# Two-layer conditioned transformer trunk with bidirectional chunked delta-rule scan and attention

A Trainium2 kernel in Tile, and a series of changes to it. Each change is traced through the code, then its result is given.

The kernel is written as Python generator threads that an `Order` object steps by a virtual clock, so the order in which the threads are resumed is the order in which instructions are emitted. `Event` waits put a reader's emission behind its writer's, and `Sem` tokens keep the number of open tiles of a tag within its slots; semaphores on the chip are derived from the emitted order. Weights stream through `wraw`, are split into a high and a low float32r part on ACT and the Vector engine, and enter three matmuls each in `mm3`. Each layer runs a feed-forward block, a mixer and a second feed-forward block, every one modulated by vectors that `ada` computes from `c`. In the mixer, `invert` builds a 64 by 64 triangular inverse per head and chunk by doubling block sizes, and `scan` applies it while carrying the state from chunk to chunk.

## The inputs

The reference program's inputs, by name, type and shape:

~~~text
x: float32 [1, 256, 1024]
c: float32 [1, 1024]
positions: int32 [1, 256]
ada_w: float32 [2, 1024, 9216]
ada_b: float32 [2, 9216]
norm_gains: float32 [2, 3, 1024]
ffn_wi: float32 [2, 2, 1024, 5632]
ffn_wo: float32 [2, 2, 2816, 1024]
w_in: float32 [2, 1024, 8064]
rpb: float32 [2, 8, 15, 31]
mu_rkv: float32 [2, 2, 3, 512]
mu_w: float32 [2, 2, 64]
mu_a: float32 [2, 2, 64]
w0: float32 [2, 2, 512]
w_up: float32 [2, 2, 64, 512]
a0: float32 [2, 2, 512]
a_up: float32 [2, 2, 64, 512]
g_up: float32 [2, 128, 512]
k_k: float32 [2, 512]
k_a: float32 [2, 512]
r_k: float32 [2, 8, 64]
gn_w: float32 [2, 512]
gn_b: float32 [2, 512]
w_branch: float32 [2, 3, 512, 1024]
w_out: float32 [2, 1024, 1024]
final_norm: float32 [1024]
~~~

## The kernel

This version passes the check below. Parts that the changes do not touch are left out, as marked.

~~~python
import math
import numpy as np
import concourse.bass as bass
import concourse.tile as tile
from concourse import mybir
from concourse._compat import with_exitstack
F32 = mybir.dt.float32
F32R = mybir.dt.float32r
I32 = mybir.dt.int32
U8 = mybir.dt.uint8
AF = mybir.ActivationFunctionType
OP = mybir.AluOpType
L, D, S, H, HD, W = 2, 1024, 256, 8, 64, 512
KT = D // 128
FF = 2816
NJ = FF // 128
KAPPA = 0.6065306597126334
RMS_EPS, GN_EPS = 1e-6, 64e-5
BIG = 1e30
TWO_PI_PARTS = (6.28125, 0.0019350051879882812, 3.0199159819e-07)
ROUND = 12582912.0
NBIG, NB8, NZ = 17, 4, 8
NRAW, NSPL, NADA, NPM = 3, 3, 2, 2
class Event:
    def __init__(self):
        self.t = None
class Sem:
    def __init__(self, n):
        self.n, self.t = n, 0.0
class Thread:
    def __init__(self, gen, prio, t):
        self.gen, self.prio, self.t, self.req = gen, prio, t, None
class Order:
    def __init__(self):
        self.threads, self.free, self.cur, self.n = [], {}, None, 0
    def spawn(self, gen, prio):
        t = Thread(gen, prio, self.cur.t if self.cur else 0.0)
        self.threads.append(t)
        self.step(t)
    def set(self, ev):
        ev.t = self.cur.t
    def release(self, sem, n=1):
        sem.n += n
        sem.t = max(sem.t, self.cur.t)
    def step(self, th):
        old, self.cur = self.cur, th
        try:
            th.req = next(th.gen)
        except StopIteration:
            self.threads.remove(th)
        self.cur = old
    def start(self, th):
        kind, a, b, _ = th.req
        if kind == "on":
            if isinstance(a, tuple):
                return min(max(th.t, self.free.get(e, 0.0)) for e in a)
            return max(th.t, self.free.get(a, 0.0))
        if kind == "wait":
            return None if a.t is None else max(th.t, a.t)
        return None if a.n < b else th.t
    def run(self):
        while self.threads:
            best = None
            for th in self.threads:
                t = self.start(th)
                if t is not None and (best is None or (t, th.prio) < best[:2]):
                    best = (t, th.prio, th)
            if best is None:
                raise RuntimeError("no thread can go on: " + ", ".join(
                    f"{th.gen.__name__}:{th.req[0]}:{getattr(th.req[1], 'n', '')}" for th in self.threads))
            t, _, th = best
            kind, a, b, lat = th.req
            if kind == "on":
                if isinstance(a, tuple):
                    i = min(range(len(a)), key=lambda q: max(th.t, self.free.get(a[q], 0.0)) + b[q])
                    a, b = a[i], b[i]
                    th.pick = a
                t = max(th.t, self.free.get(a, 0.0))
                self.free[a] = t + b
                th.t = t + b + lat
            elif kind == "wait":
                th.t = t
            else:
                a.n -= b
                th.t = max(t, a.t if a.n == 0 else 0.0)
            self.step(th)
def on(eng, dur, lat=0.25):
    return ("on", eng, dur, lat)
def wait(ev):
    return ("wait", ev, 0, 0)
def take(sem, n=1):
    return ("take", sem, n, 0)
def vec_t(n):
    return 0.07 + 1.04e-3 * n
def vec2_t(n):
    return 0.08 + 0.53e-3 * n
def act_t(n):
    return 0.1 + 0.83e-3 * n
@with_exitstack
def trunk(ctx, tc, A, out, dbg=lambda *a: None):
    nc = tc.nc
    V, S_, P = nc.vector, nc.scalar, nc.tensor
    const = ctx.enter_context(tc.tile_pool(name="const", bufs=1))
    wp = ctx.enter_context(tc.tile_pool(name="wp", bufs=2))
    act = ctx.enter_context(tc.tile_pool(name="act", bufs=1))
    tmp = ctx.enter_context(tc.tile_pool(name="tmp", bufs=2))
    ps = ctx.enter_context(tc.tile_pool(name="ps", bufs=1, space=bass.MemoryType.PSUM))
    ctx.enter_context(tc.manual_schedule())
    od = Order()
    s_raw, s_spl, s_ada = Sem(NRAW), Sem(NSPL), Sem(NADA)
    s_pm, s_px, s_big = Sem(NPM), Sem(8 - NPM), Sem(NBIG)
    s_b8, s_z = Sem(NB8), Sem(NZ)
    def pmain():
        return ps.tile([128, 2, 256], F32, name="pmain", tag="pmain", bufs=NPM)
    def paux(name, shape=(128, 512)):
        return ps.tile(list(shape), F32, name=name, tag="paux", bufs=8 - NPM)
    def big(name, shape=(128, 4, S), dt=F32):
        return act.tile(list(shape), dt, name=name, tag="b4", bufs=NBIG)
    def big8(name, shape, dt=F32):
        return act.tile(list(shape), dt, name=name, tag="b8", bufs=NB8)
    def small(name):
        return tmp.tile([128, S], F32, name=name, tag="z1", bufs=NZ)
    def free_big(n=1):
        od.release(s_big, n)
    def cload(key, shape, dt=F32, eng=nc.scalar):
        t = const.tile(list(shape), dt, name="c_" + key)
        eng.dma_start(t, A[key])
        return t
    xT = act.tile([128, KT, S], F32, name="xT")
    csb = const.tile([128, D], F32, name="csb")
    nc.sync.dma_start(csb, bass.AP(tensor=A["c"].tensor, offset=A["c"].offset, ap=[[0, 128], [1, D]]))
    for q in range(2):
        nc.scalar.dma_start(xT[:, 4 * q:4 * q + 4], A["xT"][:, 4 * q:4 * q + 4])
    gains = cload("gains", [128, 3 * L + 1, KT])
    ada_b = cload("ada_b", [128, L, 72])
    ident = cload("ident", [128, 128])
    cen = cload("cen", [128, 128])
    sel = cload("sel", [128, 2, 32])
# ... lines 139 to 143 left out
    posb = const.tile([128, S], I32, name="posb")
    nc.scalar.dma_start(posb, bass.AP(tensor=A["pos"].tensor, offset=A["pos"].offset, ap=[[0, 128], [1, S]]))
    ones = const.tile([128, 128], F32, name="ones")
    V.memset(ones, 1.0)
    eps_r = const.tile([128, 1], F32, name="eps_r")
    V.memset(eps_r, RMS_EPS)
    eps_g = const.tile([128, 1], F32, name="eps_g")
    V.memset(eps_g, GN_EPS)
    th0 = act.tile([128, D], F32, name="th0", tag="b4", bufs=NBIG)
    S_.activation(th0, csb, AF.Tanh, scale=0.5)
    V.scalar_tensor_tensor(csb, th0, 1.0, csb, op0=OP.add, op1=OP.mult)
    cosT = const.tile([128, S], F32, name="cosT")
    sinT = const.tile([128, S], F32, name="sinT")
    lvl = const.tile([128, 6, 2, 64], U8, name="lvl")
    bsel = const.tile([128, 2, 4, 128], F32R, name="bsel")
    eye2 = const.tile([128, 4, 64], F32, name="eye2")
    def late_consts():
        yield take(s_big, 2)
        for key, dst in (("lvl", lvl), ("bsel", bsel)):
            t = big("cst", tuple(dst.shape))
            nc.scalar.dma_start(t, A[key])
            yield on("DVE", 1.1)
            V.tensor_copy(dst, t)
        for s in range(2):
            yield on("DVE", 0.2)
            hs = slice(64 * s, 64 * s + 64)
            V.tensor_copy(eye2[hs], ident[hs, hs][:, None, :].to_broadcast([64, 4, 64]))
        free_big(2)
        yield take(s_z, 2)
        a, b = small("ra"), small("rb")
        yield on("DVE", 3.0)
        V.tensor_copy(a, posb)
        V.tensor_scalar(a, a, rope[:, 0:1], None, op0=OP.mult)
        V.tensor_scalar(b, a, 1.0 / (2.0 * math.pi), None, op0=OP.mult)
        V.tensor_scalar(b, b, ROUND, None, op0=OP.add)
        V.tensor_scalar(b, b, ROUND, None, op0=OP.subtract)
        for c in TWO_PI_PARTS:
            V.scalar_tensor_tensor(a, b, -c, a, op0=OP.mult, op1=OP.add)
        V.tensor_scalar(a, a, math.pi, -math.pi, op0=OP.min, op1=OP.max)
        S_.activation(sinT, a, AF.Sin)
        V.tensor_scalar(sinT, sinT, rope[:, 1:2], None, op0=OP.mult)
        V.tensor_scalar(b, a, -1.0, None, op0=OP.mult)
        V.tensor_tensor(a, a, b, op=OP.max)
        V.tensor_scalar(a, a, -1.0, math.pi / 2, op0=OP.mult, op1=OP.add)
        S_.activation(cosT, a, AF.Sin)
        V.tensor_scalar(cosT, cosT, rope[:, 2:3], rope[:, 3:4], op0=OP.mult, op1=OP.add)
        od.release(s_z, 2)
    blocks = []
    for l in range(L):
        def ff(f):
            return [(A["ffn_wi"][l, f, j], 2) for j in range(NJ)] + [(A["ffn_wo"][l, f, j], 2) for j in range(11)]
# ... lines 195 to 205 left out
    def weights():
        for i, h in halves:
            yield take(s_raw)
            raw = wp.tile([128, 1024], F32, name="wraw", bufs=NRAW)
            yield on("SP", 1.4, 2.0)
            nc.sync.dma_start(raw, blocks[i][0][:, h * 1024:(h + 1) * 1024])
            raws[i, h].raw = raw
            od.set(raws[i, h])
    def weights_hi():
        for q in halves:
            yield wait(raws[q])
            yield take(s_spl)
            hi = wp.tile([128, 1024], F32R, name="whi", bufs=NSPL)
            lo = wp.tile([128, 1024], F32R, name="wlo", bufs=NSPL)
            yield on("ACT", 0.95)
            S_.copy(hi, raws[q].raw)
            ready[q] = (hi, lo)
            od.set(his[q])
    def weights_lo():
        for q in halves:
            yield wait(his[q])
            hi, lo = ready[q]
            yield on("DVE", 1.14)
            V.tensor_tensor(lo, raws[q].raw, hi, op=OP.subtract)
            od.release(s_raw)
            od.set(avail[q])
    class Tiles:
        def __init__(self):
            self.i, self.h, self.r, self.cur = 0, 0, 0, None
        def next(self):
            if self.cur is None:
                yield wait(avail[self.i, self.h])
                self.cur = ready.pop((self.i, self.h))
            o = self.r * 128
            self.last = (self.cur[0][:, o:o + 128], self.cur[1][:, o:o + 128])
            self.r += 1
        def whole(self):
            yield wait(avail[self.i, self.h])
            self.cur = ready.pop((self.i, self.h))
            self.last = self.cur
            self.r = 8
        def done(self):
            if self.r == 8:
                od.release(s_spl)
                self.cur, self.r, self.h = None, 0, self.h + 1
                if self.h == blocks[self.i][1]:
                    self.h, self.i = 0, self.i + 1
    tl = Tiles()
    def mm3(o, w, xh, xl, first, last):
        P.matmul(o, w[0], xh, start=first, stop=False)
        P.matmul(o, w[0], xl, start=False, stop=False)
        P.matmul(o, w[1], xh, start=False, stop=last)
    class Act:
        def __init__(self, name, kt, wide=0):
            self.n, self.wide = -(-kt // 4) - 2 * wide, wide
            self.h, self.l = [], []
            for lst in (self.h, self.l):
                for _ in range(wide):
                    t = big8(name, (128, 8, S), F32R)
                    lst += [t[:, 0:4], t[:, 4:8]]
                lst += [big(name, dt=F32R) for _ in range(self.n)]
            self.ev = [Event() for _ in range(kt)]
        def hi(self, k):
            return self.h[k // 4][:, k % 4]
        def lo(self, k):
            return self.l[k // 4][:, k % 4]
        def put(self, k, src, both=False):
            yield on(("ACT", "DVE") if both else "ACT", (0.31, 0.22) if both else 0.31)
            if both and od.cur.pick == "DVE":
                V.tensor_copy(self.hi(k), src)
            else:
                S_.copy(self.hi(k), src)
            yield on("DVE", 0.34)
            V.tensor_tensor(self.lo(k), src, self.hi(k), op=OP.subtract)
            od.set(self.ev[k])
        def free(self):
            free_big(2 * self.n)
            od.release(s_b8, 2 * self.wide)
    def dense(p, a, kt):
        for k in range(kt):
            yield from tl.next()
            if a.ev[k].t is None or a.ev[k].t > od.cur.t:
                yield wait(a.ev[k])
            yield on("PE", 0.33, 0.0)
            mm3(p, tl.last, a.hi(k), a.lo(k), k == 0, k == kt - 1)
            tl.done()
    modT = [const.tile([128, 72], F32, name=f"modT{l}") for l in range(L)]
    have = {(l, v): Event() for l in range(L) for v in range(9)}
    left = {q: 8 for q in have}
    def ada_block(l, blk, raw, got):
# ... lines 296 to 303 left out
        if left[l, v] == 0:
            yield on("DVE", 0.08)
            V.tensor_add(mod(l, v), mod(l, v), ada_b[:, l, v * 8:v * 8 + 8])
            od.set(have[l, v])
    def ada(l, vs, prio):
        for blk in [v * 8 + q for v in vs for q in range(8)]:
            yield take(s_ada)
            yield take(s_big)
            raw = big("araw", (128, D))
            yield on("SP", 1.4, 2.0)
            nc.sync.dma_start(raw, A["ada_w"][l, blk])
            got = Event()
            od.set(got)
            od.spawn(ada_block(l, blk, raw, got), prio)
    def mod(l, v):
        return modT[l][:, v * 8:v * 8 + 8]
    class Stats:
        def __init__(self):
            self.acc = tmp.tile([128, S], F32, name="sqacc")
            self.n, self.left, self.ev, self.ev0 = 0, KT, Event(), Event()
        def add(self, k):
            if self.n == 0:
                self.n = 1
                yield on("ACT", 0.31)
                S_.activation(self.acc, xT[:, k], AF.Square)
                od.set(self.ev0)
            else:
                yield take(s_z)
                sq = small("sq")
                yield on("ACT", 0.31)
                S_.activation(sq, xT[:, k], AF.Square)
                yield wait(self.ev0)
                yield on("DVE", 0.34)
                V.tensor_add(self.acc, self.acc, sq)
                od.release(s_z)
            self.left -= 1
            if self.left == 0:
                od.set(self.ev)
    def residual(m, p, g, st):
        yield on("DVE", 0.4)
        V.scalar_tensor_tensor(xT[:, m], p, g[:, m:m + 1], xT[:, m], op0=OP.mult, op1=OP.add)
        od.release(s_pm)
        yield from st.add(m)
    def rstd(st):
        yield wait(st.ev)
        yield take(s_px)
        p = paux("pss")
        yield on("PE", 0.3)
        for t in range(2):
            P.matmul(p[:, 256 + t:257 + t], st.acc[:, t * 128:(t + 1) * 128], ones[:, 0:1], start=True, stop=True)
        r = tmp.tile([128, 2], F32, name="rstd")
        yield on("ACT", 1.5)
        S_.activation(r, p[:, 256:258], AF.Sqrt, scale=1.0 / D, bias=eps_r)
        yield on("DVE", 0.08)
        V.reciprocal(r, r)
        yield on("PE", 0.25)
        for t in range(2):
            P.transpose(p[:, t * 128:(t + 1) * 128], r[:, t:t + 1].to_broadcast([128, 128]), ident)
        st.r = p[:, 0:256]
    def modulated(l, n, st, ha):
        yield wait(have[l, 3 * n + 1])
        Ac = tmp.tile([128, KT], F32, name="Ac")
        yield on("DVE", 0.1)
        V.scalar_tensor_tensor(Ac, mod(l, 3 * n + 1), 1.0, gains[:, 3 * l + n], op0=OP.add, op1=OP.mult)
        yield from rstd(st)
        for k in range(KT):
            yield take(s_z)
            t = small("ht")
            yield on("DVE", 0.36)
            V.scalar_tensor_tensor(t, xT[:, k], Ac[:, k:k + 1], st.r, op0=OP.mult, op1=OP.mult)
            if k == KT - 1:
                od.release(s_px)
            od.spawn(mod_put(l, n, k, t, ha), 1)
    def mod_put(l, n, k, t, ha):
        sh = mod(l, 3 * n)[:, k:k + 1]
        yield wait(have[l, 3 * n])
        yield on("ACT", 0.4)
        S_.activation(ha.hi(k), t, AF.Identity, bias=sh)
        yield on("DVE", 0.36)
        V.scalar_tensor_tensor(ha.lo(k), t, sh, ha.hi(k), op0=OP.add, op1=OP.subtract)
        od.release(s_z)
        od.set(ha.ev[k])
    def ffn_evac(j, p, za):
        yield take(s_z)
        z = small("ffz")
        yield on("ACT", 0.31)
        S_.activation(z, p[:, 0], AF.Tanh, scale=0.5)
        yield on("DVE", 0.34)
# ... lines 392 to 397 left out
    def ffn(l, f, n, st):
        yield take(s_big, 4)
        ha = Act("h", KT)
        od.spawn(modulated(l, n, st, ha), 0)
        yield take(s_b8, 4)
        yield take(s_big, 4)
        za = Act("z", NJ, 2)
        for j in range(NJ):
            yield take(s_pm)
            p = pmain()
            for s in range(2):
                yield from dense(p[:, s], ha, KT)
            od.spawn(ffn_evac(j, p, za), 1)
        ha.free()
        nst = Stats()
        yield wait(have[l, 3 * n + 2])
        g = tmp.tile([128, KT], F32, name="g25")
        yield on("DVE", 0.07)
        V.tensor_scalar(g, mod(l, 3 * n + 2), 0.25, None, op0=OP.mult)
        for m in range(KT):
            yield take(s_pm)
            p = pmain()
            yield from dense(p[:, 0], za, NJ)
            od.spawn(residual(m, p[:, 0], g, nst), 1)
        za.free()
        return nst
    SWAP = list(range(8, 16)) + list(range(0, 8)) + list(range(16, 32))
    def half(h):
        return slice(64 * (h % 2), 64 * (h % 2) + 64)
    def head_sum(p, d, src, last):
        for hp in range(4):
            P.matmul(p[32 * hp:32 * hp + 32], sel[:, d], src[:, hp], start=d == 0, stop=last,
                     tile_position=(0, 32 * hp))
    def head_rows(src):
        hi = tmp.tile([128, S], F32R, name="rowh", bufs=1)
        lo = tmp.tile([128, S], F32R, name="rowl", bufs=1)
        yield on("ACT", 0.31)
        S_.copy(hi, src)
        yield on("DVE", 0.34)
        V.tensor_tensor(lo, src, hi, op=OP.subtract)
        return hi, lo
    def head_bcast(p, d, q, rows):
        for h in range(2):
            P.matmul(p[:, h], bsel[:, d, 2 * q + h], rows[0], start=True, stop=False)
            P.matmul(p[:, h], bsel[:, d, 2 * q + h], rows[1], start=False, stop=True)
    def copy_any(dst, src, n, f32=False):
        yield on(("ACT", "DVE"), (act_t(n), vec2_t(n) if f32 else vec_t(n)))
        if od.cur.pick == "ACT":
            S_.copy(dst, src)
        else:
            V.tensor_copy(dst, src)
    def mixer(l, st):
# ... lines 450 to 452 left out
        vec = tmp.tile([128, 14, 4], F32, name="vec", bufs=1)
        mul = tmp.tile([128, 2], F32, name="mul", bufs=1)
        gup = tmp.tile([128, 512], F32, name="gup", bufs=1)
        sgg = tmp.tile([128, S], F32, name="sgg", bufs=1)
# ... lines 457 to 459 left out
        AR, BK = [], []
        low = big("low", (128, 4, S + 2))
        dl = low[:, 2:4, 0:S + 1]
        def params():
            yield on("DVE", 0.6)
            nc.gpsimd.memset(low[:, 0:2, 0:1], 0.0)
            nc.gpsimd.memset(low[:, 0:2, S + 1:S + 2], 0.0)
            V.tensor_scalar(vec[:, 3:6], vec[:, 3:6], -1.0, None, op0=OP.mult)
            V.tensor_scalar(vec[:, 7], vec[:, 7], 0.5, None, op0=OP.mult)
            V.tensor_scalar(vec[:, 13], vec[:, 7], -1.0, 1.0, op0=OP.mult, op1=OP.add)
            V.tensor_scalar(vec[:, 10], vec[:, 10], 2.0, None, op0=OP.mult)
            V.tensor_scalar(vec[:, 11:13], vec[:, 11:13], 0.5, None, op0=OP.mult)
            V.tensor_scalar(mul[:, 1:2], mul[:, 1:2], -1.0, None, op0=OP.mult)
# ... lines 473 to 476 left out
        def evac(dst, p, ev, scale=None):
            yield on("ACT", 0.31)
            if scale is None:
                S_.copy(dst, p)
            else:
                S_.activation(dst, p, AF.Copy, scale=scale)
            od.release(s_pm)
            od.set(ev)
# ... lines 485 to 505 left out
        def low_diff():
# ... lines 507 to 510 left out
            xl_ = tmp.tile([128, 2, S], F32, name="xlow", bufs=1)
            tw = tmp.tile([65, 2, S], F32, name="tw", bufs=1)
# ... lines 513 to 520 left out
            PEND = [tmp.tile([128, 4, 4], F32, name=f"PC{d}", bufs=1) for d in range(2)]
# ... lines 522 to 530 left out
        def lowrank(d, q, tw, xl_, lw, pe):
# ... lines 532 to 541 left out
            s1 = tmp.tile([128, 2, 256], F32, name="s1", bufs=1)
# ... lines 543 to 578 left out
        def kk_norm():
# ... lines 580 to 593 left out
            nrm = tmp.tile([128, S], F32, name="nrm", bufs=1)
# ... lines 595 to 606 left out
        def finish():
            pbs = None
            for d in range(2):
                yield wait(e_rkv[d, 0])
                yield wait(e_kk)
                for q in range(2):
# ... lines 613 to 638 left out
                    V.tensor_mul(kf, kf, k)
                    by_c = lambda t: t.rearrange("p a (c t) -> p a c t", c=4)
                    ex, inc = slice(d, 64 + d), slice(1 - d, 65 - d)
                    yield on("DVE", 0.6)
# ... lines 643 to 649 left out
                    for s in range(2):
                        hs = slice(64 * s, 64 * s + 64)
                        yield on("DVE", 0.6)
                        V.scalar_tensor_tensor(bk[hs, :, :, s], by_c(ta)[hs], 0.5, iP[hs, :, :, inc], op0=OP.mult, op1=OP.mult)
                        yield on("DVE", 0.6)
                        V.tensor_mul(bk[hs, :, :, 1 - s], by_c(kf)[hs], iP[hs, :, :, inc])
                    free_big(2)
                od.set(e_ab[d])
                if d == 0:
                    yield take(s_px)
                    pbs = paux("pbs", (128, S))
                yield on("PE", 0.5)
                head_sum(pbs, d, RKV[d, 1], d == 1)
                free_big()
# ... lines 664 to 668 left out
            for d in range(2):
                yield wait(e_rkv[d, 2])
                v = RKV[d, 2]
                for q in range(2):
                    sl = slice(2 * q, 2 * q + 2)
                    yield take(s_px)
                    p = paux("pbon", (128, 2, S))
                    yield on("PE", 0.45)
                    head_bcast(p, d, q, rows)
                    if d == 0:
                        yield on("DVE", 0.6)
                        V.tensor_mul(b[:, sl], p, v[:, sl])
                    else:
                        t = tmp.tile([128, 2, S], F32, name="bt2", tag="s1", bufs=1)
# ... lines 683 to 688 left out
        e_inv = {(d, c): Event() for d in range(2) for c in range(4)}
        CH = {}
        s_ck = [Sem(2), Sem(2)]
        def invert(d, cc):
            for c in cc:
                yield wait(e_ab[d])
                yield take(s_ck[d])
                yield take(s_big, 3)
                cs_ = slice(c * 64, c * 64 + 64)
                G = big("G", (128, 4, 2, 128))
                bu = big("bu", (128, 2, 8, 64))
                txw = big("txw", (128, 4, 4, 64))
                T, TT, X, W1 = (txw[:, i] for i in range(4))
                for b in range(2):
                    hs = half(b)
                    yield take(s_px)
                    p = paux("pG", (128, 4, 128))
                    yield on("PE", 0.85)
                    for i in range(4):
                        P.matmul(p[:, i], BK[d][hs, i, c].rearrange("p a b -> p (a b)"), AR[d][hs, :, i, cs_],
                                 start=True, stop=True)
                    yield on("DVE", 0.6)
                    V.tensor_mul(G[:, :, b], p, mg[:, d][:, None, :].to_broadcast([128, 4, 128]))
                    od.release(s_px)
                yield from copy_any(TT, eye2, 256, True)
                for b in range(2):
                    hs = slice(64 * b, 64 * b + 64)
                    yield on("DVE", 0.34)
                    V.copy_predicated(TT[hs], lvl[hs, 0, d][:, None, :].to_broadcast([64, 4, 64]), G[hs, :, b, 0:64])
                yield on("DVE", 0.34)
                flip(T, TT)
                for lv in range(1, 6):
                    yield take(s_px)
                    px = paux("pX", (128, 4, 64))
                    yield on("PE", 0.6)
                    for h in range(8):
                        P.matmul(px[half(h), h // 2], G[half(h), h // 2, h % 2, 0:64], T[half(h), h // 2],
                                 start=True, stop=True)
                    yield from copy_any(X, px, 256)
                    od.release(s_px)
                    yield take(s_px)
                    pt = paux("pT", (128, 4, 64))
                    yield on("PE", 0.64)
                    for h in range(8):
                        P.matmul(pt[half(h), h // 2], X[half(h), h // 2], TT[half(h), h // 2], start=True, stop=True)
                    yield on("DVE", 0.34)
                    V.copy_predicated(TT, lvl[:, lv, d][:, None, :].to_broadcast([128, 4, 64]), pt)
                    od.release(s_px)
                    if lv < 5:
                        yield on("DVE", 0.34)
                        flip(T, TT)
                    if lv == 2:
                        yield from values(d, c, G, bu, W1, cs_)
                CH[d, c] = (G, bu, TT, W1)
                od.set(e_inv[d, c])
        def flip(t, tt):
            V.transpose(t.rearrange("p a b -> p (a b)"), tt.rearrange("p a b -> p (a b)"))
        def values(d, c, G, bu, W1, cs_):
            yield wait(e_rkv[d, 2])
            v = RKV[d, 2]
            for b in range(2):
                hs = half(b)
                yield take(s_px)
                p = paux("pBT", (128, 4, 64))
                yield on("PE", 0.4)
                for i in range(4):
                    P.transpose(p[:, i], BK[d][hs, i, c].rearrange("p a b -> p (a b)"), ident[hs, hs])
                yield from copy_any(bu[:, 0, b:8:2], p, 256)
                od.release(s_px)
            uv = bu[:, 1]
            yield take(s_px)
            p = paux("pvt", (128, 4, 64))
            yield on("PE", 0.6)
            for h in range(8):
                P.matmul(p[half(h + 1), h // 2], v[half(h), h // 2, cs_], ident[half(h), half(h)],
                         start=True, stop=True)
            yield from copy_any(uv[64:128, 0:8:2], p[64:128], 256)
            yield from copy_any(uv[0:64, 1:8:2], p[0:64], 256)
            od.release(s_px)
            yield take(s_px)
            p = paux("pMV", (128, 4, 64))
            yield on("PE", 0.6)
            for h in range(8):
                P.matmul(p[half(h), h // 2], G[half(h + 1), h // 2, h % 2, 0:64], uv[half(h + 1), h],
                         start=True, stop=True)
            yield from copy_any(W1, p, 256)
            od.release(s_px)
        e_scan = [Event(), Event()]
        def scan(d):
            ST = None
            order = list(range(4)) if d == 0 else [3, 2, 1, 0]
            for n, c in enumerate(order):
                yield wait(e_inv[d, c])
                G, bu, TT, W1 = CH[d, c]
                ar, uv, y, cs_ = AR[d], bu[:, 1], RKV[d, 2], slice(c * 64, c * 64 + 64)
                if ST is not None:
                    yield take(s_px)
                    p = paux("pAS", (128, 4, 64))
                    yield on("PE", 0.6)
                    for h in range(8):
                        P.matmul(p[half(h), h // 2], ar[half(h), 0, h // 2, cs_], ST[half(h), h // 2], start=True, stop=True)
                    yield on("DVE", 0.34)
                    V.tensor_add(W1, W1, p)
                    od.release(s_px)
                yield take(s_px)
                p = paux("pU", (128, 4, 64))
                yield on("PE", 0.6)
                for h in range(8):
                    P.matmul(p[half(h), h // 2], TT[half(h), h // 2], W1[half(h), h // 2], start=True, stop=True)
                yield on("DVE", 0.34, 0.0)
                V.tensor_copy(uv[0:64, 0:8:2], p[0:64])
# ... lines 800 to 803 left out
                if n < 3:
                    yield take(s_px)
                    p = paux("pS1", (128, 4, 64))
                    yield on("PE", 0.6)
                    for h in range(8):
                        P.matmul(p[half(h), h // 2], bu[:, 0, h], uv[:, h], start=True, stop=True)
                    sn = tmp.tile([128, 4, 64], F32, name=f"ST{d}")
                    pcb = LR[d, 0][4][:, :, c:c + 1].to_broadcast([128, 4, 64])
# ... lines 812 to 830 left out
                ST = sn
            od.set(e_scan[d])
        oC, e_oC = [], Event()
        def post():
            pvar, Y = None, []
            for d in range(2):
# ... lines 837 to 841 left out
                for q in range(2):
                    sl = slice(2 * q, 2 * q + 2)
                    yield take(s_px)
                    p = paux("pcen", (128, 2, S))
                    yield on("PE", 0.86)
                    P.matmul(p, cen, y[:, sl], start=True, stop=True)
                    yield on("ACT", 0.53, 0.0)
                    S_.activation(sq[:, sl], p, AF.Square)
# ... lines 850 to 852 left out
                if d == 0:
                    yield take(s_px)
                    pvar = paux("pvar", (128, S))
                yield on("PE", 0.5)
                head_sum(pvar, d, sq, d == 1)
                free_big()
            nrm = tmp.tile([128, S], F32, name="nrm", bufs=1)
# ... lines 860 to 867 left out
            yield take(s_big, 2)
            oC.append(Act("oC", 4))
            b = bon[0]
            for q in range(2):
                sl = slice(2 * q, 2 * q + 2)
                for d in range(2):
                    yield take(s_px)
                    p = paux("pgi", (128, 2, S))
                    yield on("PE", 0.45)
                    head_bcast(p, d, q, rows)
                    yield on("DVE", 0.6)
# ... lines 879 to 888 left out
                yield take(s_px)
                p = paux("pg", (128, 2, S))
                yield on("PE", 0.86)
                for h in range(2):
                    hp = 2 * q + h
                    P.matmul(p[:, h], gup[:, hp * 128:(hp + 1) * 128], sgg, start=True, stop=True)
                yield on("DVE", 0.6)
                V.tensor_mul(Y[0][:, sl], Y[0][:, sl], p)
                od.release(s_px)
                for h in range(2):
                    hp = 2 * q + h
                    yield from oC[0].put(hp, Y[0][:, hp], True)
            dbg("oC", Y[0], l)
            od.set(e_oC)
            free_big(3)
            od.release(s_b8, 4)
        def qk_rotary(x, e_in, e_out):
            for e in e_in:
                yield wait(e)
            yield take(s_big)
            sw = big("sw")
            yield on("DVE", 1.14)
            V.stream_shuffle(sw, x, SWAP)
            yield on("DVE", 1.14)
            V.tensor_mul(sw, sw, sinT[:, None, :].to_broadcast([128, 4, S]))
            yield on("DVE", 1.14)
            V.tensor_mul(x, x, cosT[:, None, :].to_broadcast([128, 4, S]))
            yield on("DVE", 1.14)
            V.tensor_add(x, x, sw)
            free_big()
            od.set(e_out)
        def attend(br, hps, qT, kT, vv, evs, o, pp, done):
            for e in evs:
                yield wait(e)
            for hp in hps:
                po = None
                for h in (2 * hp, 2 * hp + 1):
                    if br == 1:
                        bt = tmp.tile([128, 6, 64], F32, name=f"bt{pp}", bufs=1)
                        nc.sync.dma_start(bt, A["bt"][l, h])
                        yield on("DVE", 0.47)
                        V.scalar_tensor_tensor(bt, bt, -1.0, coln[:, None, :].to_broadcast([128, 6, 64]),
                                               op0=OP.mult, op1=OP.add)
                    yield take(s_px)
                    pS = paux("pS", (128, 2, S))
                    yield on("PE", 0.86)
                    for t in range(2):
                        P.matmul(pS[:, t], qT[half(h), h // 2, t * 128:(t + 1) * 128], kT[half(h), h // 2],
                                 start=True, stop=True)
                    pr_ = tmp.tile([128, 2, S], F32, name=f"prob{pp}", bufs=1)
                    sm = tmp.tile([128, 3, 2], F32, name=f"sm{pp}", bufs=1)
                    for t in range(2):
                        b = lnc[:, t] if br == 0 else bt[:, 2 - 2 * t:6 - 2 * t].rearrange("p a b -> p (a b)")
                        yield on("DVE", 0.34)
                        V.tensor_tensor_reduce(out=pr_[:, t], in0=pS[:, t], in1=b, scale=1.0, scalar=3.0e38,
# ... lines 944 to 951 left out
                    for t in range(2):
                        yield on(("ACT", "DVE"), (0.4, 0.26))
                        if od.cur.pick == "ACT":
                            S_.activation(pr_[:, t], pr_[:, t], AF.Copy, scale=sm[:, 2, t:t + 1])
                        else:
                            V.tensor_scalar(pr_[:, t], pr_[:, t], sm[:, 2, t:t + 1], None, op0=OP.mult)
                    yield take(s_px)
                    pT = paux("pPT", (128, 2, S))
                    yield on("PE", 0.44)
                    for j in range(2):
                        for t in range(2):
                            P.transpose(pT[:, j, t * 128:(t + 1) * 128], pr_[:, t, j * 128:(j + 1) * 128], ident)
                    pt_ = tmp.tile([128, 2, S], F32, name=f"probT{pp}", bufs=1)
                    yield from copy_any(pt_, pT, 512)
# ... lines 966 to 978 left out
        def proj(ev, dst, scale=None):
            yield take(s_pm)
            p = pmain()[:, 0]
            yield from dense(p, ha, KT)
            od.spawn(evac(dst, p, ev, scale), 1)
# ... lines 984 to 1007 left out
        def gate_evac(s, p, ev):
            yield on("ACT", 0.31)
            S_.activation(s, p, AF.Tanh, scale=0.5)
            od.release(s_pm)
            od.set(ev)
        e_t = Event()
        def sgg_evac(p):
            yield from gate_evac(sgg, p, e_t)
            yield on("DVE", 0.2)
            V.tensor_scalar(sgg, sgg, 0.5, 0.5, op0=OP.mult, op1=OP.add)
            od.set(e_sgg)
# ... lines 1019 to 1046 left out
            def v_evac(t):
                yield from copy_any(vv[:, t], p[t], 512)
                od.release(s_pm)
                od.set(ev_v[t])
# ... lines 1051 to 1056 left out
        def branch(b, o, sg):
            for m in range(KT):
# ... lines 1059 to 1070 left out
                od.spawn(merge(b, m, s, p, ev), 1)
            o.free()
        e_mg = [[Event() for _ in range(KT)] for _ in range(3)]
        def merge(b, m, s, p, ev):
# ... lines 1075 to 1077 left out
            if b == 0:
                V.scalar_tensor_tensor(g, s, 1.0, p, op0=OP.add, op1=OP.mult)
                od.release(s_pm)
            else:
                V.scalar_tensor_tensor(s, s, 1.0, p, op0=OP.add, op1=OP.mult)
                od.release(s_pm)
# ... lines 1084 to 1089 left out
            if b == 2:
                yield from ma.put(m, g, True)
        for br in range(2):
            yield from qkv(br)
# ... lines 1094 to 1101 left out
        for m in range(KT):
# ... lines 1103 to 1107 left out
            gts.append((s, ev))
        ha.free()
        yield take(s_big, 4)
        ma = Act("m", KT)
        yield wait(e_oC)
        yield from branch(2, oC[0], gts)
        free_big(2)
        nst = Stats()
        g = tmp.tile([128, KT], F32, name="g25")
        yield on("DVE", 0.07)
        V.tensor_scalar(g, mod(l, 5), 0.5, None, op0=OP.mult)
        for m in range(KT):
            yield take(s_pm)
            p = pmain()[:, 0]
            yield from dense(p, ma, KT)
            od.spawn(residual(m, p, g, nst), 1)
        ma.free()
        free_big(2)
        return nst
    def first_stats(st):
        for k in range(KT):
            yield from st.add(k)
    def modulations():
        yield from ada(0, (1, 0), 0)
        yield from ada(0, range(2, 9), 9)
        yield from ada(1, range(9), 9)
    def main():
        st = Stats()
        od.spawn(first_stats(st), 1)
        od.spawn(late_consts(), 8)
        od.spawn(modulations(), 0)
        od.spawn(weights(), 2)
        od.spawn(weights_hi(), 2)
        od.spawn(weights_lo(), 2)
        for l in range(L):
            st = yield from ffn(l, 0, 0, st)
            yield wait(st.ev)
            dbg("x1", xT, l)
            st = yield from mixer(l, st)
            yield wait(st.ev)
            dbg("x2", xT, l)
            st = yield from ffn(l, 1, 2, st)
            yield wait(st.ev)
            dbg("x3", xT, l)
        yield from rstd(st)
        for k in range(KT):
            yield on("DVE", 0.4)
            V.scalar_tensor_tensor(xT[:, k], xT[:, k], gains[:, 3 * L, k:k + 1], st.r, op0=OP.mult, op1=OP.mult)
            if k % 4 == 3:
                nc.sync.dma_start(out[:, k - 3:k + 1], xT[:, k - 3:k + 1])
        od.release(s_px)
    od.spawn(main(), 7)
    od.run()
    print("VIRTUAL", od.free)
def _layout(inp):
    f = np.float32
    g = {k: np.asarray(v) for k, v in inp.items()}
    a = {}
    a["xT"] = g["x"][0].T.reshape(KT, 128, S).transpose(1, 0, 2)
    a["c"] = g["c"][0]
    a["pos"] = g["positions"].astype(np.int32)
    gains = np.concatenate([g["norm_gains"].reshape(3 * L, D), g["final_norm"][None]])
    a["gains"] = gains.reshape(3 * L + 1, KT, 128).transpose(2, 0, 1)
    a["ada_w"] = g["ada_w"].transpose(0, 2, 1).reshape(L, 72, 128, D)
    a["ada_b"] = g["ada_b"].reshape(L, 72, 128).transpose(2, 0, 1)
    wi = g["ffn_wi"].reshape(L, 2, KT, 128, 2, NJ, 128)
    a["ffn_wi"] = wi.transpose(0, 1, 5, 3, 4, 2, 6).reshape(L, 2, NJ, 128, 2048)
    def tiles(w):
        k, n = w.shape[-2] // 128, w.shape[-1] // 128
        lead = w.shape[:-2]
        t = np.moveaxis(w.reshape(*lead, k, 128, n, 128), -2, -4)
        t = t.reshape(*lead, n * k // 16, 16, 128, 128)
        return np.moveaxis(t, -3, -2).reshape(*lead, n * k // 16, 128, 2048)
    a["ffn_wo"] = tiles(g["ffn_wo"])
    a["w_out"] = tiles(g["w_out"])
    w = g["w_in"]
    cut = lambda o, n: w[:, :, o:o + n]
    low = 9 * W
    c_in = np.concatenate([cut(low, 64), cut(low + 128, 64), cut(low + 64, 64), cut(low + 192, 64),
# ... lines 1187 to 1196 left out
    a["w_gb"] = np.concatenate([tiles(gb[:, :2]).reshape(L, 12, 128, 2048), tiles(gates[:, 2]),
                                tiles(g["w_branch"][:, 2])], axis=1)
    ch = lambda t: t.reshape(L, -1, 4, 128).transpose(0, 3, 1, 2)
    a["vec"] = np.concatenate([ch(g["mu_rkv"]), ch(g["k_k"]), ch(g["k_a"]), ch(g["r_k"]), ch(g["gn_w"]),
                               ch(g["gn_b"]), ch(g["a0"])], axis=2)
# ... lines 1202 to 1208 left out
    p = np.arange(128)
    a["ident"] = np.eye(128, dtype=f)
    same = p[:, None] // 64 == p[None] // 64
    a["cen"] = np.eye(128, dtype=f) - same.astype(f) / 64
# ... lines 1213 to 1223 left out
    a["tri"] = tri.reshape(128, 2, 130)
    s, t = np.arange(64)[:, None], np.arange(64)[None]
    mgs = np.zeros((128, 2, 2, 128), f)
    for dd in range(2):
        strict, incl = ((s < t), (s <= t)) if dd == 0 else ((s > t), (s >= t))
        blk = np.concatenate([strict, incl], 1)
        mgs[:, dd] = np.concatenate([blk, blk], 0)[:, None]
    a["mg"] = mgs[:, :, 0]
    lv = np.zeros((64, 6, 2, 64), f)
    for i in range(6):
        b = 1 << i
        low_ = (s // (2 * b) == t // (2 * b)) & (s % (2 * b) >= b) & (t % (2 * b) < b)
        lv[:, i, 0], lv[:, i, 1] = low_.T, low_
    a["lvl"] = np.concatenate([lv, lv], 0)
    i, j = np.arange(S)[:, None], np.arange(S)[None]
    cnt = (np.abs(i - j) <= 64).astype(np.int64) + (i % 4 == j % 4) + (i % 16 == j % 16)
    ln = np.where(cnt > 0, -np.log(np.maximum(cnt, 1).astype(np.float64)), BIG).astype(f)
    a["lnc"] = ln.reshape(2, 128, S).transpose(1, 0, 2)
    c0 = np.clip(np.arange(64) - 8, 0, 48)[:, None]
    col = np.where((np.arange(64)[None] >= c0) & (np.arange(64)[None] < c0 + 16), 0.0, BIG).astype(f)
    a["coln"] = np.concatenate([col, col], 0)
    q = p % 64
    rope = np.zeros((128, 4), f)
    inv = (500000.0 ** (-np.arange(8, dtype=np.float64) * 2.0 / 16)).astype(f)
    rope[:, 0] = np.where(q < 16, inv[q % 8], 0)
# ... lines 1249 to 1253 left out
def kernel(**inputs):
# ... lines 1255 to 1258 left out
    for name, a in _layout(inputs).items():
        arrays[f"in_{name}_dram"] = a
        aps[name] = nc.dram_tensor(f"in_{name}_dram", a.shape, mybir.dt.from_np(a.dtype), kind="ExternalInput").ap()
    out = nc.dram_tensor("out_0_dram", (128, KT, S), F32, kind="ExternalOutput").ap()
    with tile.TileContext(nc) as tc:
        trunk(tc, aps, out)
    r = run_bass_kernel_spmd(nc, [arrays], core_ids=[0])
    y = np.asarray(r.results[0]["out_0_dram"])
    return y.transpose(1, 0, 2).reshape(1, D, S).transpose(0, 2, 1).copy()
~~~

## The check

Each version is built for the chip and then run in the instruction-level simulator with its race detector on. The run must end, and the outputs must be finite and agree with the reference within bounds. A version can fail by a data race (a PSUM bank conflict among them), a semaphore race, a deadlock, NaN or inf, wrong values, a read of memory that it has not written, or a refusal by the build. The simulator fills memory that was never written with NaN and refuses most reads of bytes that still belong to an earlier tile. Tile gives a tile its slot at its first write; tiles of one tag take their slots in the order in which the code first writes them, while other ready work may be reordered; a deadlock over slots is found when the kernel is built.

## Change 1, to the kernel above

This one passes the check and is taken as given; a later change starts from it.

~~~diff
--- before.py
+++ after.py
@@ -376,7 +376,6 @@
             od.spawn(mod_put(l, n, k, t, ha), 1)
     def mod_put(l, n, k, t, ha):
         sh = mod(l, 3 * n)[:, k:k + 1]
-        yield wait(have[l, 3 * n])
         yield on("ACT", 0.4)
         S_.activation(ha.hi(k), t, AF.Identity, bias=sh)
         yield on("DVE", 0.36)
@@ -698,7 +697,7 @@
                 G = big("G", (128, 4, 2, 128))
                 bu = big("bu", (128, 2, 8, 64))
                 txw = big("txw", (128, 4, 4, 64))
-                T, TT, X, W1 = (txw[:, i] for i in range(4))
+                T, TT, X, W1 = (txw[:, i] for i in (d, 1 - d, 2, 3))
                 for b in range(2):
                     hs = half(b)
                     yield take(s_px)
@@ -714,9 +713,14 @@
                 for b in range(2):
                     hs = slice(64 * b, 64 * b + 64)
                     yield on("DVE", 0.34)
-                    V.copy_predicated(TT[hs], lvl[hs, 0, d][:, None, :].to_broadcast([64, 4, 64]), G[hs, :, b, 0:64])
-                yield on("DVE", 0.34)
-                flip(T, TT)
+                    V.copy_predicated(TT[hs], lvl[hs, 0, 1 - d][:, None, :].to_broadcast([64, 4, 64]), G[hs, :, b, 0:64])
+                yield take(s_px)
+                px = paux("pL", (128, 4, 64))
+                yield on("PE", 0.6)
+                for h in range(8):
+                    P.matmul(px[half(h), h // 2], TT[half(h), h // 2], ident[half(h), half(h)], start=True, stop=True)
+                yield from copy_any(T, px, 256)
+                od.release(s_px)
                 for lv in range(1, 6):
                     yield take(s_px)
                     px = paux("pX", (128, 4, 64))
@@ -726,23 +730,24 @@
                                  start=True, stop=True)
                     yield from copy_any(X, px, 256)
                     od.release(s_px)
-                    yield take(s_px)
-                    pt = paux("pT", (128, 4, 64))
-                    yield on("PE", 0.64)
+                    w = 2 if lv < 5 else 1
+                    yield take(s_px)
+                    pt = paux("pT", (128, w, 4, 64))
+                    yield on("PE", 0.6 * w)
                     for h in range(8):
-                        P.matmul(pt[half(h), h // 2], X[half(h), h // 2], TT[half(h), h // 2], start=True, stop=True)
-                    yield on("DVE", 0.34)
-                    V.copy_predicated(TT, lvl[:, lv, d][:, None, :].to_broadcast([128, 4, 64]), pt)
+                        P.matmul(pt[half(h), (1 - d) * (w - 1), h // 2], X[half(h), h // 2], TT[half(h), h // 2], start=True, stop=True)
+                        if lv < 5:
+                            P.matmul(pt[half(h), d, h // 2], TT[half(h), h // 2], X[half(h), h // 2], start=True, stop=True)
+                    yield on("DVE", 0.34 * w)
+                    if lv < 5:
+                        V.copy_predicated(txw[:, 0:2], lvl[:, lv][:, :, None, :].to_broadcast([128, 2, 4, 64]), pt)
+                    else:
+                        V.copy_predicated(TT, lvl[:, lv, 1 - d][:, None, :].to_broadcast([128, 4, 64]), pt[:, 0])
                     od.release(s_px)
-                    if lv < 5:
-                        yield on("DVE", 0.34)
-                        flip(T, TT)
                     if lv == 2:
                         yield from values(d, c, G, bu, W1, cs_)
                 CH[d, c] = (G, bu, TT, W1)
                 od.set(e_inv[d, c])
-        def flip(t, tt):
-            V.transpose(t.rearrange("p a b -> p (a b)"), tt.rearrange("p a b -> p (a b)"))
         def values(d, c, G, bu, W1, cs_):
             yield wait(e_rkv[d, 2])
             v = RKV[d, 2]
@@ -1128,14 +1133,14 @@
         for k in range(KT):
             yield from st.add(k)
     def modulations():
-        yield from ada(0, (1, 0), 0)
         yield from ada(0, range(2, 9), 9)
         yield from ada(1, range(9), 9)
     def main():
         st = Stats()
         od.spawn(first_stats(st), 1)
         od.spawn(late_consts(), 8)
-        od.spawn(modulations(), 0)
+        yield from ada(0, (1, 0), 0)
+        od.spawn(modulations(), 9)
         od.spawn(weights(), 2)
         od.spawn(weights_hi(), 2)
         od.spawn(weights_lo(), 2)
@@ -1233,7 +1238,7 @@
     for i in range(6):
         b = 1 << i
         low_ = (s // (2 * b) == t // (2 * b)) & (s % (2 * b) >= b) & (t % (2 * b) < b)
-        lv[:, i, 0], lv[:, i, 1] = low_.T, low_
+        lv[:, i, 0], lv[:, i, 1] = low_, low_.T
     a["lvl"] = np.concatenate([lv, lv], 0)
     i, j = np.arange(S)[:, None], np.arange(S)[None]
     cnt = (np.abs(i - j) <= 64).astype(np.int64) + (i % 4 == j % 4) + (i % 16 == j % 16)
~~~

## Change 2, to the kernel above

~~~diff
--- before.py
+++ after.py
@@ -1158,7 +1158,6 @@
         od.release(s_px)
     od.spawn(main(), 7)
     od.run()
-    print("VIRTUAL", od.free)
 def _layout(inp):
     f = np.float32
     g = {k: np.asarray(v) for k, v in inp.items()}
@@ -1233,7 +1232,7 @@
     for i in range(6):
         b = 1 << i
         low_ = (s // (2 * b) == t // (2 * b)) & (s % (2 * b) >= b) & (t % (2 * b) < b)
-        lv[:, i, 0], lv[:, i, 1] = low_.T, low_
+        lv[:, i, 0], lv[:, i, 1] = low_, low_.T
     a["lvl"] = np.concatenate([lv, lv], 0)
     i, j = np.arange(S)[:, None], np.arange(S)[None]
     cnt = (np.abs(i - j) <= 64).astype(np.int64) + (i % 4 == j % 4) + (i % 16 == j % 16)
~~~

The change removes the final `print` of `od.free` and exchanges the two direction planes of `lv` that `_layout` packs into `lvl`. Two things are to be checked: whether `lvl[:, lv, d]` selects in `invert` the entries of `TT` that direction `d` must update, and whether nothing after `od.run()` depends on the removed `print`.

For d = 0, `strict` is `s < t`, and `V.tensor_mul(G[:, :, b], p, ...)` with `mg` leaves exact zeros in the first 64 columns of `G` where s >= t. `low_` is true only where s lies in the upper half of its block of 2b and t in the lower half, so only at s > t. Plane 0 of `lvl` now holds `low_`. Entry (0, 1), which level 0 must take from `G`, has mask 0; entry (1, 0) has mask 1, and `G` is 0 there.

`TT` starts as `eye2`, and level 0 copies zeros onto zeros, so `flip` gives an identity `T` as well. At levels 1 to 5 `X` is the transpose of `G` and `pt` is `G` again; the mask picks s > t and copies zeros each time. Direction 1 mirrors this, with `strict` at `s > t` and `low_.T` in plane 1. `TT` therefore stays the identity through all six levels, and `pU` returns `W1` without the terms that the inverse takes from the `W1` rows of earlier steps of the chunk. These values enter `uv`, `pS1` and the state.

The `print` came after `od.run()` had emitted every instruction, and no later line reads `od.free`. The output is finite and wrong.

Verdict: it gives wrong values.

Result: the version gave wrong values.

~~~text
output 0 (1, 256, 1024): relative error 1.332e-01 (under 2e-2 is asked for); farthest at (0, 185, 662): 2.4950642585754395 for 1.1459684371948242
~~~

## Change 3, on top of change 1

This one passes the check and is taken as given; some later changes start from it.

~~~diff
--- before.py
+++ after.py
@@ -97,7 +97,7 @@
 def act_t(n):
     return 0.1 + 0.83e-3 * n
 @with_exitstack
-def trunk(ctx, tc, A, out, dbg=lambda *a: None):
+def trunk(ctx, tc, A, out):
     nc = tc.nc
     V, S_, P = nc.vector, nc.scalar, nc.tensor
     const = ctx.enter_context(tc.tile_pool(name="const", bufs=1))
@@ -903,7 +903,6 @@
                 for h in range(2):
                     hp = 2 * q + h
                     yield from oC[0].put(hp, Y[0][:, hp], True)
-            dbg("oC", Y[0], l)
             od.set(e_oC)
             free_big(3)
             od.release(s_b8, 4)
@@ -1147,13 +1146,10 @@
         for l in range(L):
             st = yield from ffn(l, 0, 0, st)
             yield wait(st.ev)
-            dbg("x1", xT, l)
             st = yield from mixer(l, st)
             yield wait(st.ev)
-            dbg("x2", xT, l)
             st = yield from ffn(l, 1, 2, st)
             yield wait(st.ev)
-            dbg("x3", xT, l)
         yield from rstd(st)
         for k in range(KT):
             yield on("DVE", 0.4)
@@ -1163,7 +1159,6 @@
         od.release(s_px)
     od.spawn(main(), 7)
     od.run()
-    print("VIRTUAL", od.free)
 def _layout(inp):
     f = np.float32
     g = {k: np.asarray(v) for k, v in inp.items()}
~~~

## Change 4, on top of change 3

~~~diff
--- before.py
+++ after.py
@@ -20,7 +20,7 @@
 TWO_PI_PARTS = (6.28125, 0.0019350051879882812, 3.0199159819e-07)
 ROUND = 12582912.0
 NBIG, NB8, NZ = 17, 4, 8
-NRAW, NSPL, NADA, NPM = 3, 3, 2, 2
+NRAW, NSPL, NADA, NPM = 2, 3, 2, 2
 class Event:
     def __init__(self):
         self.t = None
@@ -97,7 +97,7 @@
 def act_t(n):
     return 0.1 + 0.83e-3 * n
 @with_exitstack
-def trunk(ctx, tc, A, out):
+def trunk(ctx, tc, A, out, dbg=lambda *a: None):
     nc = tc.nc
     V, S_, P = nc.vector, nc.scalar, nc.tensor
     const = ctx.enter_context(tc.tile_pool(name="const", bufs=1))
~~~

The change lowers `NRAW` from 3 to 2, which sizes both `s_raw` and the `wraw` slots, and restores an unused `dbg` parameter with a default on `trunk`. Two things are to be checked: whether `weights`, `weights_hi` and `weights_lo` can always advance with two `wraw` slots, and whether both readers of a `wraw` tile are emitted before `s_raw` lets its slot be reused.

`weights`, `weights_hi` and `weights_lo` all walk `halves` in the same order, and `tl` consumes the halves in that order. Let `main` wait on `avail[q]`. Every half before q has passed `weights_lo`, which calls `od.release(s_raw)` just before `od.set(avail[q])`, so the two `s_raw` tokens are free or held by q and the half after it. Every half before q has also passed `done()`, which returned its `s_spl`, so q holds one of the three or finds all three free. The load, `S_.copy(hi, ...)` and the subtraction for q can therefore each go on, and no circle closes with two slots.

A `wraw` tile has two readers: `S_.copy(hi, raws[q].raw)`, emitted before `od.set(his[q])`, and `V.tensor_tensor(lo, raws[q].raw, hi, ...)`, emitted after the wait on that event. Only then is `s_raw` released. The load two halves later must take that token before it creates its tile and emits `nc.sync.dma_start`, so its first write into the reused slot follows both readers, and the derived semaphores make the DMA wait for them. `NRAW` sizes the tokens and `bufs` alike. The `dbg` parameter has a default, and `trunk(tc, aps, out)` still binds.

Verdict: it passes the check.

Result: the version passed the check.

## Change 5, to the kernel above

~~~diff
--- before.py
+++ after.py
@@ -1135,7 +1135,8 @@
         st = Stats()
         od.spawn(first_stats(st), 1)
         od.spawn(late_consts(), 8)
-        od.spawn(modulations(), 0)
+        yield from ada(0, (1, 0), 0)
+        od.spawn(modulations(), 9)
         od.spawn(weights(), 2)
         od.spawn(weights_hi(), 2)
         od.spawn(weights_lo(), 2)
~~~

The change runs `ada(0, (1, 0), 0)` inside `main` before the weight threads start, then spawns the unaltered `modulations` at priority 9. Two things are to be checked: whether `mod(0, 0)` and `mod(0, 1)` hold their sums with `ada_b` at every read by `modulated` and `mod_put`, and whether `left` and `have` stay correct over every `ada_block` run for those vectors.

Vectors 0 and 1 of layer 0 are read for n = 0 only: `Ac` reads `mod(0, 1)` after `wait(have[0, 1])`, and `mod_put` reads `mod(0, 0)` after `wait(have[0, 0])`. Both events follow the `V.tensor_add` of `ada_b` in the run inside `main`. `modulations` then starts at the time t when `main` leaves `ada`, and repeats vector 1 first. Each block holds its thread for 1.4 + 2.0, so no repeated block of vector 1 is spawned before t + 3.4, and none of vector 0, the ninth, before t + 30.6.

`have[0, 1]` is eight blocks old at t, so `Ac` is requested at t with priority 0. The last `ht` is due at t + 4.09 + 7 × 0.61 = t + 8.4. A 1.14 step of `weights_lo` ahead of each of the ten Vector steps makes that 19.8, and each `mod_put` adds one ACT and one Vector step. Every read is thus emitted before a repeated block of its vector.

`left[0, 0]` and `left[0, 1]` start at 8 and reach 0 once, in the first run. The repeat takes them below 0, so `if left[l, v] == 0` adds no second bias and sets no event again. Vectors 2 to 8 start later; their readers wait on `have`, and the read of `mod(l, 5)`, with no wait printed, follows all of the mixer's products with `ha`, which `modulated` fills only after `have[l, 4]`.

Verdict: it passes the check.

Result: the version passed the check.

## Change 6, on top of change 3

~~~diff
--- before.py
+++ after.py
@@ -1159,6 +1159,7 @@
         od.release(s_px)
     od.spawn(main(), 7)
     od.run()
+    print("VIRTUAL", od.free)
 def _layout(inp):
     f = np.float32
     g = {k: np.asarray(v) for k, v in inp.items()}
@@ -1233,7 +1234,7 @@
     for i in range(6):
         b = 1 << i
         low_ = (s // (2 * b) == t // (2 * b)) & (s % (2 * b) >= b) & (t % (2 * b) < b)
-        lv[:, i, 0], lv[:, i, 1] = low_, low_.T
+        lv[:, i, 0], lv[:, i, 1] = low_.T, low_
     a["lvl"] = np.concatenate([lv, lv], 0)
     i, j = np.arange(S)[:, None], np.arange(S)[None]
     cnt = (np.abs(i - j) <= 64).astype(np.int64) + (i % 4 == j % 4) + (i % 16 == j % 16)
~~~

The change prints `od.free` after `od.run()` again and exchanges the two direction planes of `lv` that `_layout` packs into `lvl`. Two things are to be checked: whether `lvl[hs, 0, 1 - d]` and `lvl[:, lv, 1 - d]` select the entries of `TT` that direction `d` must update, and whether the paired `copy_predicated` into `txw[:, 0:2]` gives `T` and `TT` matching masks.

For d = 0, `TT` is `txw[:, 1]`, and its masks are `lvl[hs, 0, 1]` and `lvl[:, lv, 1]`. Plane 1 now holds `low_`, which is true only at s > t. In the first 64 columns of `G`, `mg` keeps entries only where `strict`, `s < t`, holds and makes the rest exact zeros. Level 0 therefore writes zeros onto the zeros of `eye2`, and `TT` stays the identity. For d = 1, `TT` is `txw[:, 0]`, plane 0 is `low_.T`, true at s < t, and `G` lives at s > t: the same miss.

`pL` makes `T` the identity too. In the paired copy with d = 0, slot 1 of `pt` is TT G TT = `G`, non-zero at s < t and masked to s > t; slot 0 is its transpose, non-zero at s > t and masked by `low_.T` to s < t. The two masks are transposes of each other, so they match, yet both select only zeros. Level 5 masks `pt[:, 0]`, again `G`, with `low_`.

After six levels `TT` is still the identity, so `pU` equals `W1` and the terms that the inverse takes from the `W1` rows of earlier steps inside the chunk are missing from `uv` and from `pS1`. The `print` only reads host numbers after `od.run()`. The output is finite and wrong.

Verdict: it gives wrong values.

Result: the version gave wrong values.

~~~text
output 0 (1, 256, 1024): relative error 1.332e-01 (under 2e-2 is asked for); farthest at (0, 185, 662): 2.495063066482544 for 1.1459684371948242
~~~
